# A change to a kernel

A Trainium2 kernel in raw Bass. Each change is traced through the code before it is run; then its result is given, and at the end why.

## The inputs

From the reference program:

~~~python
D_MODEL = 1024
BATCH = 1
SEQ = 1024
DEPTH = 1
DEC_BATCH = 1
DEC_SEQ = 64
PAST_LEN = 2048
CHUNK = 64
N_META = 16
EPS = 1e-6
D_POOL = D_MODEL // 2
POOL_WINDOWS = (2, 4, 8, 16)
N_POOL_GROUPS = len(POOL_WINDOWS)
POOL_GROUP_DIM = D_POOL // N_POOL_GROUPS
POOL_PAD = max(POOL_WINDOWS) - 1
GLA_HEADS = 4
GLA_DK = D_MODEL // 16
GLA_DV = D_MODEL // 8
D_QK = GLA_HEADS * GLA_DK
D_V = GLA_HEADS * GLA_DV
GATE_RANK = 16
GATE_TAU = 16.0
D_MIX = D_POOL + D_V
IN_SPLITS = (D_POOL, D_POOL + D_QK, D_POOL + 2 * D_QK, D_POOL + 2 * D_QK + D_V, D_POOL + 2 * D_QK + 2 * D_V)
D_IN = D_POOL + 2 * D_QK + 2 * D_V + GATE_RANK
N_GROUPS = 4
EXPERTS_PER_GROUP = 8
N_EXPERTS = N_GROUPS * EXPERTS_PER_GROUP
D_EXPERT = D_MODEL // 2
MOE_BLOCK = 128
kernel_name = 'hybrid_pool_gla_hiermoe_stream_step'
_drawn_inputs = setup_inputs
def setup_inputs(seed: int = 0) -> dict:
    key = jax.random.key(seed)
    ks = jax.random.split(key, 24)
    n = lambda i, shape: jax.random.normal(ks[i], shape, jnp.float32)
    return {
        'x_prompt': n(0, (BATCH, SEQ, D_MODEL)),
        'x_sample': n(1, (DEC_BATCH, DEC_SEQ, D_MODEL)),
        'state_pool': n(2, (DEPTH, DEC_BATCH, POOL_PAD, D_POOL)),
        'state_gla': n(3, (DEPTH, DEC_BATCH, GLA_HEADS, GLA_DK, GLA_DV)),
        'meta_tokens': n(4, (N_META, D_MODEL)),
        'norm_mix': 1.0 + 0.02 * n(5, (DEPTH, D_MODEL)),
        'w_in': n(6, (DEPTH, D_MODEL, D_IN)) * D_MODEL ** -0.5,
        'w_gate_up': n(7, (DEPTH, GATE_RANK, D_QK)) * GATE_RANK ** -0.5,
        'b_gate': 0.1 * n(8, (DEPTH, D_QK)),
        'w_pool': n(9, (DEPTH, N_POOL_GROUPS, POOL_GROUP_DIM, POOL_GROUP_DIM)) * POOL_GROUP_DIM ** -0.5,
        'pool_scale': 1.0 + 0.02 * n(10, (DEPTH, D_POOL)),
        'gla_norm': 1.0 + 0.02 * n(11, (DEPTH, D_V)),
        'w_out': n(12, (DEPTH, D_MIX, D_MODEL)) * D_MIX ** -0.5,
        'norm_ffn': 1.0 + 0.02 * n(13, (DEPTH, D_MODEL)),
        'w_router_group': n(14, (DEPTH, D_MODEL, N_GROUPS)) * D_MODEL ** -0.5,
        'b_router_group': 0.01 * n(15, (DEPTH, N_GROUPS)),
        'w_router_expert': n(16, (DEPTH, D_MODEL, N_EXPERTS)) * D_MODEL ** -0.5,
        'b_router_expert': 0.01 * n(17, (DEPTH, N_EXPERTS)),
        'w_expert_gate': n(18, (DEPTH, N_EXPERTS, D_MODEL, D_EXPERT)) * D_MODEL ** -0.5,
        'w_expert_up': n(19, (DEPTH, N_EXPERTS, D_MODEL, D_EXPERT)) * D_MODEL ** -0.5,
        'w_expert_down': n(20, (DEPTH, N_EXPERTS, D_EXPERT, D_MODEL)) * D_EXPERT ** -0.5,
        'norm_final': 1.0 + 0.02 * n(21, (D_MODEL,)),
    }
def setup_inputs(seed=0):
    import zlib
    import numpy as np
    out = dict(_drawn_inputs(seed))
    spreads = {}
    factors = {'gla_norm': 8.667,
     'b_router_group': 64.0,
     'b_router_expert': 5.051,
     'norm_final': 7.523,
     'pool_scale': 5.149,
     'norm_ffn': 2.994}
    for name, (base, spread) in spreads.items():
        noise = np.random.default_rng([zlib.crc32(name.encode()), seed]).standard_normal(out[name].shape)
        drawn = base * np.exp(spread * noise) if base else spread * noise
        out[name] = __import__('jax').numpy.asarray(drawn.astype(out[name].dtype))
    for name, factor in factors.items():
        out[name] = (out[name] * factor).astype(out[name].dtype)
    return out
~~~

## The kernel

This version passes the check below. Parts that the changes do not touch are left out, as marked.

~~~python
from contextlib import ExitStack
import concourse.bass as bass
from concourse import mybir
import numpy as np
F32 = mybir.dt.float32
BF16 = mybir.dt.bfloat16
I32 = mybir.dt.int32
ALU = mybir.AluOpType
ACT = mybir.ActivationFunctionType
AX = mybir.AxisListType
P = 128
D = 1024
KD = D // P
SEQ = 1024
SAMPLE = 64
CHUNK = 64
META = 16
PADS = CHUNK - META
TILES = (SAMPLE + PADS + META + SEQ) // P
# ... lines 20 to 36 left out
NE = GROUPS * PER_GROUP
# ... lines 38 to 40 left out
BLOCK = 96
TOKENS = SAMPLE + META + SEQ
PICKS = 2
EXTRA_PER_E = (TOKENS - 1) // BLOCK
EXTRA = (PICKS * TOKENS - 1) // BLOCK
PICK_ROWS = PICKS * TILES * P
EARLY_ROWS = PICK_ROWS - PICKS * P
OUT_ROWS = [SAMPLE] + [P] * (TILES - 1)
NO_ROW = 4096
# ... lines 50 to 56 stand in the diff
REST = D // 4
REST_AT = [(6, 0), (7, 0), (6, REST)]
# ... lines 59 to 65 stand in the diff
    COL[_n] = (_at, _at + _w)
    _at += _w
N_CONST = _at
def constants():
# ... lines 70 to 72 left out
    def put(name, v):
        c[:, COL[name][0]:COL[name][1]] = v
# ... lines 75 to 78 left out
    put("count_fix", np.concatenate([w / np.minimum(np.arange(META) + 1, w) for w in WINDOWS])[None, :])
    put("iota_block", (SPREAD * (np.arange(BLOCK) % RUN) + np.arange(BLOCK) // RUN)[None, :])
    put("iota_e", np.arange(NE)[None, :])
    put("first_g", GROUPS - np.arange(GROUPS)[None, :])
# ... lines 83 to 88 stand in the diff
    return c
def wait_parted(eng, sem, value, parted):
    eng.wait_ge(sem, value)
    if not isinstance(value, int):
        eng.sem_inc(parted, 1)
class Steps:
    def __init__(self, eng, sem):
        self.eng, self.sem, self.per, self.n, self.base = eng, sem, None, 0, 0
# ... lines 97 to 99 left out
    def __call__(self, ins):
        ins.then_inc(self.sem, 1)
        self.n += 1
    def settle(self):
        self.eng.wait_ge(self.sem, self.base + self.n)
    def then(self, ins):
        self(ins)
        self.settle()
    def end(self):
        assert self.per in (None, self.n)
        self.per = self.n
def build(nc, x_all, state_pool, state_gla, norm_mix, w_in, w_gate_up, b_gate, w_pool, pool_scale, gla_norm, w_out,
# ... lines 112 to 117 stand in the diff
            return ctx.enter_context(nc.sbuf_tensor(name, shape, dt))
        def sem(name):
            return ctx.enter_context(nc.semaphore(name))
# ... lines 121 to 132 left out
        cst = sb("cst", [P, N_CONST])
        def con(name, rows=P):
            return cst[0:rows, COL[name][0]:COL[name][1]]
        ident = con("ident")
# ... lines 137 to 139 left out
        before_bf = sb("before_bf", [P, P], BF16)
        causal_i = sb("causal_i", [P, P], I32)
        g_mix = sb("g_mix", [P, KD])
# ... lines 143 to 150 left out
        ss_own = sb("ss_own", [P, 3])
        b_r_sb = sb("b_r_sb", [P, NL])
        h_all = sb("h_all", [P, TILES, D])
# ... lines 154 to 184 left out
        hs = sb("hs", [P, KD, P])
        hss = sb("hss", [P, 1])
        hnT = sb("hnT", [P, KD, P])
# ... lines 188 to 200 left out
        prod = sb("prod", [P, PICKS, NE])
        prod_e = sb("prod_e", [P, PICKS, NE])
        at_rank = sb("at_rank", [P, PICKS, BLOCK])
        counts = sb("counts", [P, NE])
        token = sb("token", [P, PICKS])
        rk = sb("rk", [P, PICKS])
        rank_all = sb("rank_all", [P, TILES, PICKS])
        e_all = sb("e_all", [P, TILES, PICKS])
        gate_all = sb("gate_all", [P, TILES, PICKS])
        idx_f = sb("idx_f", [BLOCK, NE])
        idx_i = sb("idx_i", [BLOCK, NE], I32)
# ... lines 212 to 226 left out
        rows = [spare[0:BLOCK, 0:D], xs[0:BLOCK, :, :].rearrange("p k n -> p (k n)")]
        rowsT = [xnT[:, :, 0:BLOCK], hnT[:, :, 0:BLOCK]]
        first_bank = (bank[0], bank[5])
        first_sel = gate_work[:, 0, 0, 0:BLOCK]
        sig = mixT[:, 0:3, :].rearrange("p k n -> p (k n)")
        gs = mixT[:, 3:6, :].rearrange("p k n -> p (k n)")
        hid = [osq[:, 0:3, :].rearrange("p k n -> p (k n)"), silu_r[:, 0:3, :].rearrange("p k n -> p (k n)")]
# ... lines 234 to 241 stand in the diff
        x_lo = sb("x_lo", [P, EXTRA])
        x_hi = sb("x_hi", [P, EXTRA])
        x_at = sb("x_at", [P, 4])
        def lot(n):
            return arena[:, n * D:(n + 1) * D]
        y1 = [lot(2 * i) for i in range(TILES)]
# ... lines 248 to 254 stand in the diff
            setup_dve setup_pool w_up_zero z_ready qk_ready ge_ready eb_ready enb_ready edec_ready u_ready er_ready v_ready kz_ready
            osq_ready rs_ready xs_ready hs_ready rexp_ready
            xnT_ready ga_ready cum_ready dec_ready qi_ready ki_ready kdec_ready sums_ready pooled_ready silu_ready
# ... lines 258 to 264 stand in the diff
        g_in = [sem(f"g_in{b}") for b in range(2)]
        u_in = [sem(f"u_in{b}") for b in range(2)]
        d_in = [sem(f"d_in{b}") for b in range(2)]
# ... lines 268 to 274 stand in the diff
        GATE_SMALL, STATE_SMALL, LATE_SMALL = 1 + ZQ, 4, 7
# ... lines 276 to 279 left out
        @block.sync
# ... lines 281 to 287 stand in the diff
            ]
# ... lines 289 to 303 left out
            assert (len(gate_small), len(state_small), len(late_small)) == (GATE_SMALL, STATE_SMALL, LATE_SMALL)
# ... lines 305 to 313 stand in the diff
                load_w_in("w_u_in", U0, Q0)
                for out, src in state_small:
                    sp.dma_start(out, src).then_inc(s["state_small_in"], 16)
                load_w_in("w_r_in", R0, D_IN - ZC)
                sp.dma_start(h_all[:, 1, :], x_tiles[:, 1, :]).then_inc(s["x1_in"], 16)
                load_w_in("w_v_in", V0, R0)
                for out, src in late_small:
# ... lines 321 to 357 stand in the diff
            with sp.If(n_x > 0):
                with sp.Fori(0, EXTRA) as n:
                    with sp.If(n < n_x):
                        e = sp.value_load(steer[0:1, bass.ds(n + 1, 1)], min_val=0, max_val=NE - 1)
                        sp.dma_start(wg[0], w_eg[bass.ds(e * D, D), :].rearrange("(p k) n -> p k n", k=KD)).then_inc(s["x_w"], 16)
                        sp.dma_start(wu[0], w_eu[bass.ds(e * D, D), :].rearrange("(p k) n -> p k n", k=KD)).then_inc(s["x_w"], 16)
                        sp.dma_start(wd[0], w_ed[bass.ds(e * FF, FF), :].rearrange("(k p) n -> p k n", p=P)).then_inc(s["x_w"], 16)
                        wait_parted(sp, s["x_stored"], 16 * n + 16, s["parted"])
# ... lines 366 to 368 left out
            for i in range(TILES):
                for k, y in ((0, y1[i]), (1, y2[i])):
# ... lines 371 to 377 stand in the diff
                    sp.dma_start(y_prompt[(i - 1) * P:i * P, :], y2[i]).then_inc(s["outs_stored"], 16)
            sp.wait_ge(s["outs_stored"], 16 * (2 * PAIRS + 2 + TILES))
        @block.gpsimd
        def _(pool):
# ... lines 382 to 385 left out
            def windows(i, first=False):
                pool.wait_ge(s["u_ready"], i + 1)
                w = HIST + P
                g = s["pool_steps"]
                nc.gpsimd.tensor_tensor(sum2[:, :, 1:w], u_ext[:, :, 1:w], u_ext[:, :, 0:w - 1], ALU.add).then_inc(g, 1)
                pool.wait_ge(g, 3 * i + 1)
                nc.gpsimd.tensor_tensor(sum4[:, 1:, 3:w], sum2[:, 1:, 3:w], sum2[:, 1:, 1:w - 2], ALU.add).then_inc(g, 1)
                pool.wait_ge(g, 3 * i + 2)
# ... lines 394 to 417 stand in the diff
                    wait_parted(pool, ye_stored[b], 16 * t, s["parted"])
                nc.gpsimd.tensor_copy(pick_idx[b][:, :], idx_i[:, bass.ds(e, 1)]).then_inc(s["pick_idx_ready"], 1)
                wait_parted(pool, s["pick_idx_ready"], e + 1, s["parted"])
                wait_parted(pool, s["ye_ready"], YE_STEPS * (e + 1), s["parted"])
                nc.gpsimd.indirect_dma_start(y_dram, bass.IndirectOffsetOnAxis(ap=pick_idx[b][:, :], axis=0), ye[b], None,
                                             bounds_check=PICK_ROWS - 1, oob_is_err=False).then_inc(ye_stored[b], 16)
            pool.wait_ge(s["u_kept"], 2)
            pool.wait_ge(s["pooled_ready"], TILES)
            pool.memset(rows[0], 0.0).then_inc(s["first_rows_zero"], 1)
# ... lines 427 to 449 stand in the diff
            pool.wait_ge(s["pe_eT"], NE)
# ... lines 451 to 462 stand in the diff
        def _(act):
            A = nc.scalar.activation
            front = Steps(act, s["act_front"])
            back = Steps(act, s["act_back"])
            once = Steps(act, s["act_once"])
            final = Steps(act, s["act_fin"])
            def rstd(steps, x, squares, out):
# ... lines 470 to 472 left out
                wait_parted(act, steps.sem, steps.base + steps.n, s["parted"])
            def x_scale(steps, i, first=False):
                x = h_all[:, bass.ds(i, 1), :]
                if not first:
                    wait_parted(act, s["pe_xT"], 2 * i, s["parted"])
# ... lines 478 to 519 left out
            def front_end(i, first=False):
# ... lines 521 to 523 left out
                A(v_sb[:, :], bank[6][:, :], ACT.Copy).then_inc(s["v_ready"], 1)
                act.wait_ge(s["pe_kT"], i + 1)
                A(kz[:, :], bank[2][:, 0:PAIRS * P], ACT.Copy).then_inc(s["kz_ready"], 1)
# ... lines 527 to 529 left out
                for r in range(2):
                    A(osq[:, r::2, :], o_of(r), ACT.Square).then_inc(s["osq_ready"], 1)
            def back_h(j, first=False):
                act.wait_ge(s["h_added"], j + 1)
# ... lines 534 to 539 stand in the diff
                act.wait_ge(s["hs_ready"], j + 1)
                for k in range(PICKS):
                    act.dma_start(hn_dram[bass.ds(j * (PICKS * P) + k * P, P), :], hs[:, :, :].rearrange("p k n -> p (k n)")).then_inc(s["hn_stored"], 16)
            def back_o(j, steps=back):
# ... lines 544 to 546 left out
                A(flat, flat, ACT.Exp, scale=-0.5).then_inc(s["rs_ready"], 1)
            def back_router(j):
                act.wait_ge(s["logits_ready"], j + 1)
                A(eG[:, :], dG[:, :], ACT.Exp, accum_out=rt[:, 8:9]).then_inc(s["rexp_ready"], 1)
                A(rt[:, 9:10], rt[:, 7:8], ACT.Exp).then_inc(s["rexp_ready"], 1)
            def body(i, first=False, last=False, second=False):
                front.begin(i)
                front_z(i, first)
                if not first:
                    back.begin(i - 1)
                    back_o(i - 1)
                if second:
                    scale_w_out(2, KD - 1)
                if not (first or second):
                    back_router(i - 2)
                front_gates(i, first)
                if second:
                    scale_w_out(KD - 1, KD)
                front_u(i, first)
                if first:
                    act.wait_ge(s["x1_in"], 16)
                if second:
                    act.wait_ge(s["x_rest_in"], 16)
                if not last:
                    x_scale(front, i + 1)
                front_r(i, first)
                front_pool(i, first, mixT_last if last else mixT)
                if last:
                    front_end(i)
                    back_o(i, once)
                if not first:
                    back_h(i - 1, second)
                    back.end()
                if not last:
                    front_end(i, first)
                    front.end()
# ... lines 583 to 589 left out
            act.wait_ge(s["setup_dve"], 4)
# ... lines 591 to 593 left out
            act.wait_ge(s["late_small_in"], 16 * LATE_SMALL)
# ... lines 595 to 601 left out
            once.then(A(ss_own[:, 0:1], ss_own[:, 0:1], ACT.Identity, bias=eps[:, 0:1]))
            back_router(j - 1)
# ... lines 604 to 617 stand in the diff
                act.wait_ge(s["pe_g"], e + 1)
                if not (first and b == 0):
                    act.wait_ge(s["hid_ready"], 2 * e)
                A(sig[:, 0:NH], bank[2 + b][:, 0:NH], ACT.Exp, scale=-1.0).then_inc(s["sig_ready"], 1)
                act.wait_ge(s["pe_d"], e + 1)
                if not first:
                    act.wait_ge(ye_stored[b], 16 * t)
                for half in range(2):
                    A(ye[b][:, half * OWN:(half + 1) * OWN], bank[6 + half][0:BLOCK, 0:OWN], ACT.Copy).then_inc(s["ye_ready"], 1)
                for g, (n, c) in enumerate(REST_AT):
                    A(ye[b][g * TG:(g + 1) * TG, 2 * OWN:D], bank[n][BLOCK:P, c:c + REST], ACT.Copy).then_inc(s["ye_ready"], 1)
            act.wait_ge(s["hn_stored"], 16 * PICKS * TILES)
# ... lines 630 to 649 left out
            for i in range(TILES):
# ... lines 651 to 654 left out
                A(fss[0:r, i:i + 1], fss[0:r, i:i + 1], ACT.Exp, scale=-0.5).then_inc(s["frstd_ready"], 1)
        @block.vector
        def _(dve):
# ... lines 658 to 660 left out
            rank = Steps(dve, s["dve_rank"])
            once = Steps(dve, s["dve_once"])
            V.memset(one_dv[:, :], 1.0 / DV).then_inc(s["setup_dve"], 1)
            V.memset(ones_bf[:, :], 1.0).then_inc(s["setup_dve"], 1)
            V.memset(counts[:, :], 0.0).then_inc(s["setup_dve"], 1)
            V.memset(eps[:, :], EPS).then_inc(s["setup_dve"], 1)
# ... lines 667 to 676 stand in the diff
                    dve.wait_ge(s["pe_v"], i)
                for half in range(2):
                    dve.wait_ge(s["pe_xT"], 2 * i + half + 1)
                    k = slice(half * KD // 2, (half + 1) * KD // 2)
                    V.tensor_tensor(xnT[:, k, :], bank[half][:, :].rearrange("p (k n) -> p k n", n=P),
                                    g_mix[:, k].unsqueeze(2).to_broadcast([P, KD // 2, P]), ALU.mult).then_inc(s["xnT_ready"], 1)
# ... lines 683 to 708 left out
            def front_pool(i, first=False):
# ... lines 710 to 717 left out
                for g in range(NG):
                    src = sum2 if g in (0, 2) else sum4
# ... lines 720 to 829 left out
            def back_weights(j):
                dve.wait_ge(s["rexp_ready"], 2 * j + 2)
                rank.then(V.tensor_scalar(rt[:, 4:5], rt[:, 9:10], 1.0, rt[:, 8:9], ALU.add, ALU.mult))
                rank.then(V.reciprocal(rt[:, 5:6], rt[:, 4:5]))
# ... lines 834 to 839 stand in the diff
                rank(V.tensor_tensor(counts[:, :], bank[7][:, 128:128 + NE], counts[:, :], ALU.add))
                Mk = M[:, :, :, :].rearrange("p k g e -> p k (g e)")
                rank(V.tensor_tensor(prod[:, :, :], Mk, R[:, :].unsqueeze(1).to_broadcast([P, PICKS, NE]), ALU.mult))
# ... lines 843 to 854 stand in the diff
                rank(V.tensor_tensor(M_tok[:, :, :], Mk, token[:, :].unsqueeze(2).to_broadcast([P, PICKS, NE]), ALU.mult))
                first_of_tile = rt[:, 10:11]
                rank.then(V.tensor_tensor(first_of_tile, Mk[:, 0, 0:1], Mk[:, 1, 0:1], ALU.add))
                dve.wait_ge(s["pe_rank"], j + 1)
                rank.then(V.tensor_tensor(R[:, :], bank[7][:, 64:64 + NE], counts[:, :], ALU.add))
                V.tensor_scalar(first_sel, con("iota_block"), R[:, 0:1], first_of_tile, ALU.is_equal, ALU.mult).then_inc(s["first_sel_ready"], 1)
                rank(V.tensor_tensor(counts[:, :], bank[7][:, 128:128 + NE], counts[:, :], ALU.add))
                rank.then(V.tensor_tensor(prod[:, :, :], Mk, R[:, :].unsqueeze(1).to_broadcast([P, PICKS, NE]), ALU.mult))
                rank.then(V.tensor_reduce(rk[:, :], prod[:, :, :], AX.X, ALU.add))
                rank(V.tensor_scalar(at_rank[:, 0, :], con("iota_block"), rk[:, 0:1], None, ALU.is_equal))
                V.tensor_scalar(at_rank[:, 1, :], con("iota_block"), rk[:, 1:2], None, ALU.is_equal).then_inc(s["onehot_ready"], 1)
# ... lines 866 to 871 stand in the diff
                V.tensor_tensor(idx_f[:, :], idx_f[:, :], bank[7][0:BLOCK, 192:192 + NE], ALU.add).then_inc(s["idx_added"], 1)
            def body(i, first=False, last=False, second=False, third=False):
                ranking = not (first or second)
                front.begin(i)
                if not first:
                    back.begin(i - 1)
                    back_o(i - 1)
                front_gates(i, first)
                if ranking:
                    rank.begin(i - 2)
                    back_rank(i - 2, third)
                front_decays(i, first)
                if ranking:
                    back_idx(i - 2)
                    back_weights(i - 2)
                if first:
                    dve.wait_ge(s["pe_hist_T"], 1)
                    V.tensor_copy(u_ext[:, :, 0:HIST], bank[7][:, 0:NG * HIST].rearrange("p (g n) -> p g n", g=NG)).then_inc(s["history_in"], 1)
                    dve.wait_ge(s["state_small_in"], 16 * STATE_SMALL)
                    dve.wait_ge(s["history_in"], 1)
                front_pool(i, first)
                front_silu(i)
                if not (first or last):
                    back_h(i - 1)
                    back_turned(i - 1, second)
                if not last:
                    x_turned(i + 1)
                front_gla(i, first)
# ... lines 900 to 906 stand in the diff
            dve.wait_ge(s["late_small_in"], 16 * LATE_SMALL)
            body(1, second=True)
# ... lines 909 to 933 left out
            V.tensor_copy(first_idx[:, :], idx_f[:, 0:1]).then_inc(s["first_idx_ready"], 1)
# ... lines 935 to 940 left out
            def rows_turned(e, b, halves=range(2)):
                for half in halves:
                    if isinstance(e, int) and e == 0 and half == 0:
# ... lines 944 to 949 stand in the diff
                                    g_ffn[:, k].unsqueeze(2).to_broadcast([P, KD // 2, BLOCK]), ALU.mult).then_inc(s["eT_ready"], 1)
# ... lines 951 to 953 left out
            V.tensor_tensor(idx_i[:, :], idx_f[:, :], bank[7][0:BLOCK, 192:192 + NE], ALU.add).then_inc(s["idx_ready"], 1)
# ... lines 955 to 958 left out
            def expert(t, b, last=False):
                e = 2 * t + b
                moe.begin(e)
                dve.wait_ge(s["sig_ready"], e + 1)
# ... lines 963 to 968 left out
                    V.tensor_tensor(hid[b][:, part], bank[4 + half][:, 0:NH // 2], gs[:, part], ALU.mult).then_inc(s["hid_ready"], 1)
# ... lines 970 to 993 left out
                st(V.tensor_tensor(own_x[:, :, :], con("iota_x").unsqueeze(2).to_broadcast([P, EXTRA, NE]),
                                   upto[:, :].unsqueeze(1).to_broadcast([P, EXTRA, NE]), ALU.is_ge))
# ... lines 996 to 1008 left out
            once.then(V.tensor_copy(token[:, :], con("pick")))
# ... lines 1010 to 1014 left out
                st(V.tensor_scalar(x_lo[:, :], con("edge_x"), x_at[:, 0:1], None, ALU.is_le))
                st(V.tensor_scalar(x_hi[:, :], con("edge_x"), float(BLOCK), x_at[:, 0:1], ALU.add, ALU.is_gt))
                st(V.tensor_tensor(x_lo[:, :], x_lo[:, :], x_hi[:, :], ALU.mult))
                st(V.tensor_tensor(x_hi[:, :], x_lo[:, :], con("edge_x"), ALU.mult))
# ... lines 1019 to 1062 left out
                                       op0=ALU.mult, op1=ALU.add).then_inc(s["fin_ready"], 1)
            def normalize(i):
# ... lines 1065 to 1071 stand in the diff
                if i:
                    normalize(i - 1)
            normalize(TILES - 1)
        @block.tensor
        def _(pe):
            mm = nc.tensor.matmul
# ... lines 1078 to 1246 left out
            def body(i, first=False, second=False, last=False):
                ranking = not (first or second)
                proj_z(i, first)
                proj_qk_gate(i, first)
                if ranking:
                    ranks(i - 2)
                proj_u(i, first)
                if first:
                    pe.wait_ge(s["state_small_in"], 16 * STATE_SMALL)
                    turn_history()
                if ranking:
                    mark(i - 2)
                proj_r(i, first)
                if not (first or last):
                    project_out(i - 1)
                    pool_mix(i)
                proj_v(i, 0, 6, first)
                if first or last:
                    pool_mix(i)
                if not (first or last):
                    turn_h(i - 1)
                proj_v(i, 6, KD)
                if not last:
                    if not first:
                        pe.wait_ge(s["hnT_ready"], 2 * i)
                    turn_x(i + 1)
                turn_k(i)
                scores(i)
                chunk_products(i)
                if last:
                    pe.wait_ge(s["mixo_ready"], i)
                    for k in range(KD):
                        out_step(0, k, bank[0], mixT)
                elif not first:
                    router(i - 1)
# ... lines 1282 to 1291 stand in the diff
                body(i)
            body(TILES - 1, last=True)
# ... lines 1294 to 1313 left out
            done.then_inc(s["pe_half_out"], 1)
# ... lines 1315 to 1317 left out
            router_own(1).then_inc(s["pe_router"], 1)
# ... lines 1319 to 1321 left out
                    last = turn(bank[4 + 2 * n][0:HIST, g * P:(g + 1) * P], u_keep[:, n, g, :], P)
            last.then_inc(s["pe_small_T"], 1)
            keep_busy(ROWS_BUSY)
            pe.wait_ge(s["setup_pool"], 3)
            pe.wait_ge(rows_in[0], 16)
            for half in range(2):
                for k in range(4):
                    c = (4 * half + k) * P
                    mm(first_bank[half][:, k * BLOCK:(k + 1) * BLOCK], rows[0][:, c:c + P], ident[0:BLOCK, 0:BLOCK], start=k == 0, stop=False,
                       skip_group_check=True)
# ... lines 1332 to 1334 left out
            pe.wait_ge(s["hs_ready"], TILES)
# ... lines 1336 to 1342 stand in the diff
            last.then_inc(s["pe_eT"], 1)
# ... lines 1344 to 1347 left out
            def turn_rows(e, b, count):
                pe.wait_ge(rows_in[b], count)
                for half in range(2):
                    for k in range(4):
                        c = (4 * half + k) * P
                        last = turn(bank[half][:, k * BLOCK:(k + 1) * BLOCK], rows[b][:, c:c + P], BLOCK)
                last.then_inc(s["pe_eT"], 1)
# ... lines 1355 to 1382 left out
            def expert(t, b, last=False):
                e = 2 * t + b
                first = isinstance(e, int) and e == 0
                pe.wait_ge(s["eT_ready"], 1 if first else 2 * e + 2)
                pe.wait_ge(g_in[b], 16 * t + 16)
                up(bank[2 + b], wg[b], b, first=first).then_inc(s["pe_g"], 1)
                pe.wait_ge(u_in[b], 16 * t + 16)
                if first:
                    pe.wait_ge(s["pool_out_ready"], 2)
                for half in range(2):
                    up(bank[4 + half], wu[b], b, HALVES[half]).then_inc(s["pe_u2"], 1)
                if not last:
                    turn_rows(e + 1, 1 - b, 16 * (t + b) + 16)
                pe.wait_ge(d_in[b], 16 * t + 16)
                pe.wait_ge(s["hid_ready"], 2 * e + 2)
                if not (isinstance(t, int) and e == 0):
                    pe.wait_ge(s["ye_ready"], YE_STEPS * e)
                down(b).then_inc(s["pe_d"], 1)
# ... lines 1401 to 1409 left out
            pe.wait_ge(s["ye_ready"], YE_STEPS * NE)
# ... lines 1411 to 1430 left out
def kernel(**inputs):
# ... lines 1432 to 1435 left out
    pads = np.zeros((PADS, D), np.float32)
# ... lines 1437 to 1470 left out
~~~

## The check

Each version is built for the chip and then run in the instruction-level simulator with its race detector on. The run must end, and the outputs must be finite and agree with the reference within bounds. A version can fail by a data race, a semaphore race, a deadlock, NaN or inf, wrong values, a read of memory that it has not written, or a refusal by the build. The simulator fills memory that was never written with NaN and refuses most reads of bytes that still belong to an earlier tile. The race detector takes semaphore waits and drains, with what follows from them, as order. Queue order serves between TensorE's matmuls and transposes, except in the row-tile case below; on another engine it does not order a compute instruction's write after an earlier compute instruction's read, whatever the distance. It also counts as data races, when nothing orders them, two engines on one PSUM bank and 32-partition quadrant, reads included; two matmuls from different row tiles of one tiling mode into one bank and quadrant; and two Pool instructions in which different Q7 cores both read or both write the same 16 partitions, the cores being counted from each operand's start partition. A wait on an engine's compute instruction covers its earlier compute instructions. Most reads of SBUF or PSUM bytes last written under another tensor's name are refused, padding included.

## Change 1, to the kernel above

~~~diff
--- before.py
+++ after.py
@@ -50,7 +50,7 @@
 SPREAD = 16
 RUN = BLOCK // SPREAD
 BIG = 3.0e38
-START_BUSY, ROWS_BUSY = 36, 44
+START_BUSY, ROWS_BUSY = 54, 44
 TG = 32
 TGS = BLOCK // TG
 OWN = 3 * D // 8
@@ -59,7 +59,7 @@
 assert TGS * TG == BLOCK == P - TG and 2 * OWN + REST == D
 _WIDTHS = [("ident", P), ("keep", PAIRS * P), ("causal", P), ("before", P), ("count_fix", NG * META),
            ("iota_block", BLOCK), ("iota_e", NE), ("first_g", GROUPS), ("first_e", PER_GROUP), ("pick", PICKS),
-           ("valid", 1), ("block_edge", EXTRA_PER_E), ("iota_x", EXTRA), ("edge_x", EXTRA)]
+           ("valid", 1), ("pad_row", 1), ("block_edge", EXTRA_PER_E), ("iota_x", EXTRA), ("edge_x", EXTRA)]
 COL = {}
 _at = 0
 for _n, _w in _WIDTHS:
@@ -83,6 +83,7 @@
     put("first_e", PER_GROUP - np.arange(PER_GROUP)[None, :])
     put("pick", p + P * np.arange(PICKS)[None, :] - NO_ROW)
     put("valid", (p < SAMPLE) | (p >= SAMPLE + PADS))
+    put("pad_row", NO_ROW * (1 - ((p < SAMPLE) | (p >= SAMPLE + PADS))))
     put("block_edge", BLOCK * (1 + np.arange(EXTRA_PER_E))[None, :])
     put("iota_x", np.arange(EXTRA)[None, :])
     put("edge_x", BLOCK * np.arange(EXTRA)[None, :])
@@ -112,6 +113,7 @@
           norm_ffn, w_router, b_router, w_eg, w_eu, w_ed, norm_final, const,
           y_prompt, y_sample, pool_prompt, gla_prompt, pool_sample, gla_sample):
     hn_dram = nc.dram_tensor("hn_rows", (PICK_ROWS, D), F32, kind="Internal").ap()
+    block_dram = nc.dram_tensor("block_rows", (NE * BLOCK, D), F32, kind="Internal").ap()
     y_dram = nc.dram_tensor("pick_rows", (PICK_ROWS, D), F32, kind="Internal").ap()
     with ExitStack() as ctx:
         def sb(name, shape, dt=F32):
@@ -234,8 +236,13 @@
         ye = [v_spare[0:BLOCK, :], hs[0:BLOCK, :, :].rearrange("p k n -> p (k n)")]
         NH = KF * BLOCK
         assert NH <= 3 * P
+        rk_over = sb("rk_over", [P, PICKS])
+        slot_of = sb("slot_of", [P, PICKS])
+        slot_i = sb("slot_i", [P, PICKS], I32)
+        slot_last = sb("slot_last", [P, PICKS], I32)
+        hs_last = hnT
         first_idx = sb("first_idx", [BLOCK, 1], I32)
-        rows_idx = [sb(f"rows_idx{b}", [BLOCK, 1], I32) for b in range(2)]
+        x_rows_idx = sb("x_rows_idx", [BLOCK, 1], I32)
         pick_idx = [sb(f"pick_idx{b}", [BLOCK, 1], I32) for b in range(2)]
         idx_xf = sb("idx_xf", [BLOCK, EXTRA])
         idx_xi = sb("idx_xi", [BLOCK, EXTRA], I32)
@@ -248,7 +255,7 @@
         y2 = [lot(2 * i + 1) for i in range(TILES)]
         g_fin = lot(2 * TILES)
         fss = sb("fss", [P, TILES])
-        names = ("""consts_in gate_small_in state_small_in late_small_in xs_half_ready history_in x0_in x1_in x_rest_in w_z_in w_qk_in w_u_in w_r_in w_v_in
+        names = ("""ident_in consts_in gate_small_in state_small_in late_small_in xs_half_ready history_in x0_in x1_in x_rest_in w_z_in w_qk_in w_u_in w_r_in w_v_in
             w_out_in w_out_scaled hn_stored
             pe_xT pe_z pe_gate pe_qk pe_u pe_r pe_v pe_pool pe_kT pe_scores pe_kv pe_o pe_ones pe_wout pe_hT
             pe_router pe_rank pe_idx first_idx_ready first_sel_ready first_rows_zero pe_half_out pe_own_T pe_first_rows pe_hist_T pe_small_T
@@ -258,7 +265,7 @@
             mixp_ready mixo_ready h_added hnT_ready logits_ready routes_ready onehot_ready sc_ready sB_ready sA_ready idx_added
             u_kept own_added own_rstd_ready s_sample_ready pool_out_ready outs_stored idx_ready slots_ready
             parted dve_front dve_back dve_back_o dve_rank dve_once dve_moe dve_fin act_front act_back act_once act_fin history_kept pool_steps
-            pe_eT pe_g pe_u2 pe_d sig_ready hid_ready eT_ready ye_ready row_idx_ready
+            pe_eT pe_g pe_u2 pe_d sig_ready hid_ready eT_ready ye_ready blocks_zero slot_ready sorted_stored
             x_tab_dve x_tab_pe x_idx_ready x_w x_rows x_pe x_dve x_act x_stored x_pool pick_idx_ready
             fin_ready frstd_ready g_fin_in""").split()
         s = {n: sem(n) for n in names}
@@ -268,7 +275,7 @@
         rows_in = [sem(f"rows_in{b}") for b in range(2)]
         ye_stored = [sem(f"ye_stored{b}") for b in range(2)]
         y_in = [sem(f"y_in{i}") for i in range(TILES)]
-        out_ready = [sem(f"out_ready{i}") for i in range(TILES)]
+        out_ready = sem("out_ready")
         w_in_v = w_in.rearrange("(p k) n -> p k n", k=KD)
         ZQ = 4
         ZC = P // ZQ
@@ -281,7 +288,7 @@
         def _(sp):
             x_tiles = x_all.rearrange("(t p) n -> p t n", p=P)
             sp.dma_start(h_all[:, 0, :], x_tiles[:, 0, :]).then_inc(s["x0_in"], 16)
-            sp.dma_start(cst[:, :], const).then_inc(s["consts_in"], 16)
+            sp.dma_start(ident, const[:, COL["ident"][0]:COL["ident"][1]]).then_inc(s["ident_in"], 16)
             gate_small = [
                 (b_gate_sb[:, :], b_gate.rearrange("(g p) -> p g", p=P)),
                 *[(w_up_sb[q * ZC + ZC - RANK:(q + 1) * ZC, :], w_gate_up) for q in range(ZQ)],
@@ -305,9 +312,10 @@
             def load_w_in(name, a, b):
                 sp.dma_start(w_in_sb[:, :, a:b], w_in_v[:, :, a:b]).then_inc(s[name], 16)
             with nc.allow_non_contiguous_dma("vectors of a few elements per partition"):
-                sp.dma_start(g_mix[:, :], norm_mix.rearrange("(p k) -> p k", k=KD)).then_inc(s["consts_in"], 16)
+                sp.dma_start(g_mix[:, :], norm_mix.rearrange("(p k) -> p k", k=KD)).then_inc(s["ident_in"], 16)
                 load_w_in("w_z_in", D_IN - ZC, D_IN)
                 load_w_in("w_qk_in", Q0, V0)
+                sp.dma_start(cst[:, COL["ident"][1]:], const[:, COL["ident"][1]:]).then_inc(s["consts_in"], 16)
                 sp.wait_ge(s["w_up_zero"], 1)
                 for out, src in gate_small:
                     sp.dma_start(out, src).then_inc(s["gate_small_in"], 16)
@@ -321,37 +329,55 @@
                     sp.dma_start(out, src).then_inc(s["late_small_in"], 16)
             sp.dma_start(w_out_sb, w_out.rearrange("(k p) n -> p k n", p=P)).then_inc(s["w_out_in"], 16)
             sp.dma_start(h_all[:, 2:, :], x_tiles[:, 2:, :]).then_inc(s["x_rest_in"], 16)
+            sp.dma_start(block_dram.rearrange("(a b) n -> a b n", b=PADS),
+                         x_all[SAMPLE:SAMPLE + PADS, :].unsqueeze(0).to_broadcast([NE * BLOCK // PADS, PADS, D])).then_inc(s["blocks_zero"], 16)
             sp.wait_ge(s["s_sample_ready"], 1)
             with nc.allow_non_contiguous_dma("state of the sample"):
                 for p in range(PAIRS):
                     sp.dma_start(gla_sample[2 * p:2 * p + 2].rearrange("h k v -> (h k) v"), s_sample[:, p, :]).then_inc(s["outs_stored"], 16)
-            def load_weights(t, b):
-                e = 2 * t + b
+            def load_gate(e, b):
                 sp.dma_start(wg[b], w_eg[bass.ds(e * D, D), :].rearrange("(p k) n -> p k n", k=KD)).then_inc(g_in[b], 16)
-                if isinstance(t, int) and b == 1:
-                    sp.wait_ge(s["pe_half_out"], 2)
-                    sp.wait_ge(s["hn_stored"], 16 * PICKS * TILES)
-                if not isinstance(t, int):
-                    sp.wait_ge(s["pe_u2"], 2 * (e - 1))
+            def load_up(e, b):
                 sp.dma_start(wu[b], w_eu[bass.ds(e * D, D), :].rearrange("(p k) n -> p k n", k=KD)).then_inc(u_in[b], 16)
-                if isinstance(t, int) and b == 1:
-                    sp.wait_ge(rows_in[1], 16)
-                if not isinstance(t, int):
-                    sp.wait_ge(s["pe_d"], e - 1)
+            def load_down(e, b):
                 sp.dma_start(wd[b], w_ed[bass.ds(e * FF, FF), :].rearrange("(k p) n -> p k n", p=P)).then_inc(d_in[b], 16)
+            def load_rows(e, b):
+                sp.dma_start(rows[b], block_dram[bass.ds(e * BLOCK, BLOCK), :]).then_inc(rows_in[b], 16)
             sp.wait_ge(s["pe_v"], TILES)
-            load_weights(0, 0)
-            load_weights(0, 1)
+            load_gate(0, 0)
+            load_up(0, 0)
+            load_down(0, 0)
+            load_gate(1, 1)
+            sp.wait_ge(s["pe_half_out"], 2)
+            sp.wait_ge(s["hn_stored"], 16 * PICKS * TILES)
+            load_up(1, 1)
+            sp.wait_ge(s["sorted_stored"], 16 * PICKS * TILES)
+            load_rows(1, 1)
+            load_down(1, 1)
             sp.wait_ge(s["sA_ready"], TILES)
             for p in range(PAIRS):
                 sp.dma_start(gla_prompt[2 * p:2 * p + 2].rearrange("h k v -> (h k) v"), sA[:, p, :]).then_inc(s["outs_stored"], 16)
             sp.wait_ge(s["pool_out_ready"], 2)
             sp.dma_start(pool_sample, pool_out[0]).then_inc(s["outs_stored"], 16)
             sp.dma_start(pool_prompt, pool_out[1]).then_inc(s["outs_stored"], 16)
-            with sp.Fori(1, NE // 2) as t:
-                for b in range(2):
-                    sp.wait_ge(s["pe_g"], 2 * t + b - 1)
-                    load_weights(t, b)
+            sp.wait_ge(s["pe_eT"], 1)
+            load_rows(2, 0)
+            def load_expert(t, b, last=False):
+                e = 2 * t + b
+                sp.wait_ge(s["pe_g"], e - 1)
+                load_gate(e, b)
+                sp.wait_ge(s["pe_u2"], 2 * (e - 1))
+                load_up(e, b)
+                if not last:
+                    sp.wait_ge(s["pe_eT"], e)
+                    load_rows(e + 1, 1 - b)
+                sp.wait_ge(s["pe_d"], e - 1)
+                load_down(e, b)
+            with sp.Fori(1, NE // 2 - 1) as t:
+                load_expert(t, 0)
+                load_expert(t, 1)
+            load_expert(NE // 2 - 1, 0)
+            load_expert(NE // 2 - 1, 1, last=True)
             sp.wait_ge(s["slots_ready"], 1)
             n_x = sp.value_load(steer[0:1, 0:1], min_val=0, max_val=EXTRA)
             sp.wait_ge(s["pe_d"], NE)
@@ -371,7 +397,7 @@
                     at_row = (PICKS * i + k) * P
                     sp.dma_start(y[0:OUT_ROWS[i], :], y_dram[at_row:at_row + OUT_ROWS[i], :]).then_inc(y_in[i], 16)
             for i in range(TILES):
-                sp.wait_ge(out_ready[i], 1)
+                sp.wait_ge(out_ready, i + 1)
                 if i == 0:
                     sp.dma_start(y_sample, y2[i][0:SAMPLE, :]).then_inc(s["outs_stored"], 16)
                 else:
@@ -394,24 +420,19 @@
                 nc.gpsimd.tensor_tensor(sum2[:, 2:, 7:w], sum4[:, 2:, 7:w], sum4[:, 2:, 3:w - 4], ALU.add).then_inc(g, 1)
                 pool.wait_ge(g, 3 * i + 3)
                 nc.gpsimd.tensor_tensor(sum4[:, 3:, 15:w], sum2[:, 3:, 15:w], sum2[:, 3:, 7:w - 8], ALU.add).then_inc(s["sums_ready"], 1)
+            def sort(j, index, src):
+                wait_parted(pool, s["slot_ready"], j + 1, s["parted"])
+                for k in range(PICKS):
+                    nc.gpsimd.indirect_dma_start(block_dram, bass.IndirectOffsetOnAxis(ap=index[:, k:k + 1], axis=0),
+                                                 src[:, :, :].rearrange("p k n -> p (k n)"), None,
+                                                 bounds_check=NE * BLOCK - 1, oob_is_err=False).then_inc(s["sorted_stored"], 16)
             pool.wait_ge(s["history_in"], 1)
             windows(0)
-            with pool.Fori(1, TILES) as i:
+            windows(1)
+            pool.wait_ge(s["blocks_zero"], 16)
+            with pool.Fori(2, TILES) as i:
+                sort(i - 2, slot_i, hs)
                 windows(i)
-            def gather(t, b):
-                e = 2 * t + b
-                rows_of = hn_dram
-                if isinstance(t, int) and e == 0:
-                    index = first_idx[:, :]
-                    rows_of = hn_dram[0:EARLY_ROWS, :]
-                elif isinstance(t, int):
-                    index = idx_i[:, e:e + 1]
-                else:
-                    index = rows_idx[b][:, :]
-                    nc.gpsimd.tensor_copy(index, idx_i[:, bass.ds(e, 1)]).then_inc(s["row_idx_ready"], 1)
-                    wait_parted(pool, s["row_idx_ready"], e - 3, s["parted"])
-                nc.gpsimd.indirect_dma_start(rows[b], None, rows_of, bass.IndirectOffsetOnAxis(ap=index, axis=0),
-                                             bounds_check=(EARLY_ROWS if isinstance(t, int) and e == 0 else PICK_ROWS) - 1, oob_is_err=False).then_inc(rows_in[b], 16)
             def scatter(t, b, first=False):
                 e = 2 * t + b
                 if not first:
@@ -427,23 +448,17 @@
             pool.wait_ge(s["first_rows_zero"], 1)
             pool.wait_ge(s["hn_stored"], 16 * PICKS * (TILES - 1))
             pool.wait_ge(s["first_idx_ready"], 1)
-            gather(0, 0)
+            nc.gpsimd.indirect_dma_start(rows[0], None, hn_dram[0:EARLY_ROWS, :], bass.IndirectOffsetOnAxis(ap=first_idx[:, :], axis=0),
+                                         bounds_check=EARLY_ROWS - 1, oob_is_err=False).then_inc(rows_in[0], 16)
+            sort(TILES - 2, slot_i, hs)
+            pool.wait_ge(s["hs_ready"], TILES)
+            sort(TILES - 1, slot_last, hs_last)
             pool.wait_ge(s["idx_ready"], 1)
-            pool.wait_ge(s["hn_stored"], 16 * PICKS * TILES)
-            gather(0, 1)
-            pool.wait_ge(s["pe_eT"], 1)
-            gather(1, 0)
-            pool.wait_ge(s["pe_eT"], 2)
-            gather(1, 1)
             scatter(0, 0, first=True)
             scatter(0, 1, first=True)
-            with pool.Fori(2, NE // 2) as t:
-                for b in range(2):
-                    wait_parted(pool, s["pe_eT"], 2 * t + b - 1, s["parted"])
-                    gather(t, b)
-                    scatter(t - 1, b)
-            for b in range(2):
-                scatter(NE // 2 - 1, b)
+            with pool.Fori(1, NE // 2) as t:
+                scatter(t, 0)
+                scatter(t, 1)
             pool.wait_ge(s["slots_ready"], 1)
             n_x = pool.value_load(steer[0:1, 0:1], min_val=0, max_val=EXTRA)
             pool.wait_ge(s["x_idx_ready"], 1)
@@ -451,12 +466,12 @@
             with pool.If(n_x > 0):
                 with pool.Fori(0, EXTRA) as n:
                     with pool.If(n < n_x):
-                        nc.gpsimd.tensor_copy(rows_idx[0][:, :], idx_xi[:, bass.ds(n, 1)]).then_inc(s["x_pool"], 1)
+                        nc.gpsimd.tensor_copy(x_rows_idx[:, :], idx_xi[:, bass.ds(n, 1)]).then_inc(s["x_pool"], 1)
                         wait_parted(pool, s["x_pool"], n + 1, s["parted"])
-                        nc.gpsimd.indirect_dma_start(rows[0], None, hn_dram, bass.IndirectOffsetOnAxis(ap=rows_idx[0][:, :], axis=0),
+                        nc.gpsimd.indirect_dma_start(rows[0], None, hn_dram, bass.IndirectOffsetOnAxis(ap=x_rows_idx[:, :], axis=0),
                                                      bounds_check=PICK_ROWS - 1, oob_is_err=False).then_inc(s["x_rows"], 16)
                         wait_parted(pool, s["x_act"], (1 + YE_STEPS) * (n + 1), s["parted"])
-                        nc.gpsimd.indirect_dma_start(y_dram, bass.IndirectOffsetOnAxis(ap=rows_idx[0][:, :], axis=0), ye[0], None,
+                        nc.gpsimd.indirect_dma_start(y_dram, bass.IndirectOffsetOnAxis(ap=x_rows_idx[:, :], axis=0), ye[0], None,
                                                      bounds_check=PICK_ROWS - 1, oob_is_err=False).then_inc(s["x_stored"], 16)
                         wait_parted(pool, s["x_stored"], 16 * n + 16, s["parted"])
         @block.scalar
@@ -534,6 +549,7 @@
                 if not first:
                     act.wait_ge(s["pe_hT"], 2 * j)
                     wait_parted(act, s["hn_stored"], 16 * PICKS * j, s["parted"])
+                    wait_parted(act, s["sorted_stored"], 16 * PICKS * j, s["parted"])
                 h = h_all[:, bass.ds(j, 1), :]
                 rstd(back, h.rearrange("p a n -> p (a n)"), hs[:, :, :].rearrange("p k n -> p (k n)"), hss[:, 0:1])
                 A(hs[:, :, :], h.rearrange("t a (p k) -> t (a k) p", k=KD), ACT.Copy, scale=hss[:, 0:1]).then_inc(s["hs_ready"], 1)
@@ -604,14 +620,13 @@
             own_squares(1)
             once.then(A(ss_own[:, 2:3], ss_own[:, 1:2], ACT.Ln, bias=ss_own[:, 0:1]))
             A(ss_own[:, 2:3], ss_own[:, 2:3], ACT.Exp, scale=-0.5).then_inc(s["own_rstd_ready"], 1)
-            act.wait_ge(s["pe_hT"], 2 * j)
-            act.wait_ge(s["hn_stored"], 16 * PICKS * j)
+            act.wait_ge(s["pe_router"], TILES)
             act.wait_ge(s["own_rstd_ready"], 1)
-            A(hs[:, :, :], h_all[:, j:j + 1, :].rearrange("t a (p k) -> t (a k) p", k=KD), ACT.Copy, scale=ss_own[:, 2:3]).then_inc(s["hs_ready"], 1)
+            A(hs_last[:, :, :], h_all[:, j:j + 1, :].rearrange("t a (p k) -> t (a k) p", k=KD), ACT.Copy, scale=ss_own[:, 2:3]).then_inc(s["hs_ready"], 1)
             act.wait_ge(s["hs_ready"], j + 1)
             for k in range(PICKS):
                 at_row = (PICKS * j + k) * P
-                act.dma_start(hn_dram[at_row:at_row + P, :], hs[:, :, :].rearrange("p k n -> p (k n)")).then_inc(s["hn_stored"], 16)
+                act.dma_start(hn_dram[at_row:at_row + P, :], hs_last[:, :, :].rearrange("p k n -> p (k n)")).then_inc(s["hn_stored"], 16)
             back_router(j)
             def expert(t, b, first=False):
                 e = 2 * t + b
@@ -667,10 +682,6 @@
             dve.wait_ge(s["act_once"], 3)
             V.tensor_scalar(xs[:, KD // 2:, :], h_all[:, 0, :].rearrange("t (p k) -> t k p", k=KD)[:, KD // 2:, :], xss[:, 0:1], None,
                             ALU.mult).then_inc(s["xs_half_ready"], 1)
-            dve.wait_ge(s["consts_in"], 32)
-            V.tensor_copy(before_bf[:, :], con("before")).then_inc(s["setup_dve"], 1)
-            V.tensor_copy(causal_i[:, :], con("causal")).then_inc(s["setup_dve"], 1)
-            V.tensor_copy(token[:, :], con("pick")).then_inc(s["setup_dve"], 1)
             V.memset(idx_f[:, :], float(NO_ROW)).then_inc(s["idx_added"], 1)
             def x_turned(i, first=False):
                 if not first:
@@ -834,6 +845,12 @@
                 gates = gate_all[:, bass.ds(j, 1), :].rearrange("p a k -> p (a k)")
                 rank(V.tensor_copy(gates[:, 0:1], rt[:, 5:6]))
                 rank(V.tensor_tensor(gates[:, 1:2], rt[:, 5:6], rt[:, 9:10], ALU.mult))
+            def block_slots(e_of, out, pads=None):
+                rank.then(V.tensor_scalar(rk_over[:, :], rk[:, :], float(BLOCK), float(NO_ROW), ALU.is_ge, ALU.mult))
+                if pads is not None:
+                    once.then(V.tensor_scalar(rk_over[:, :], rk_over[:, :], pads, None, ALU.add))
+                rank.then(V.scalar_tensor_tensor(out=slot_of[:, :], in0=e_of, scalar=float(BLOCK), in1=rk[:, :], op0=ALU.mult, op1=ALU.add))
+                V.tensor_tensor(out[:, :], slot_of[:, :], rk_over[:, :], ALU.add).then_inc(s["slot_ready"], 1)
             def back_rank(j, first=False):
                 dve.wait_ge(s["pe_rank"], j + 1)
                 rank.then(V.tensor_tensor(R[:, :], bank[7][:, 64:64 + NE], counts[:, :], ALU.add))
@@ -843,12 +860,16 @@
                 rank.then(V.tensor_tensor(prod_e[:, :, :], Mk, con("iota_e").unsqueeze(1).to_broadcast([P, PICKS, NE]), ALU.mult))
                 rank.then(V.tensor_reduce(rk[:, :], prod[:, :, :], AX.X, ALU.add))
                 rank(V.tensor_copy(rank_all[:, bass.ds(j, 1), :].rearrange("p a k -> p (a k)"), rk[:, :]))
-                rank(V.tensor_reduce(e_all[:, bass.ds(j, 1), :].rearrange("p a k -> p (a k)"), prod_e[:, :, :], AX.X, ALU.add))
+                e_of = e_all[:, bass.ds(j, 1), :].rearrange("p a k -> p (a k)")
+                rank(V.tensor_reduce(e_of, prod_e[:, :, :], AX.X, ALU.add))
                 if not first:
                     dve.wait_ge(s["pe_idx"], j)
                 for k in range(PICKS):
                     rank(V.tensor_scalar(at_rank[:, k, :], con("iota_block"), rk[:, k:k + 1], None, ALU.is_equal))
                 V.tensor_tensor(M_tok[:, :, :], Mk, token[:, :].unsqueeze(2).to_broadcast([P, PICKS, NE]), ALU.mult).then_inc(s["onehot_ready"], 1)
+                if not first:
+                    dve.wait_ge(s["sorted_stored"], 16 * PICKS * j)
+                block_slots(e_of, slot_i, con("pad_row") if first else None)
             def last_rank(j):
                 Mk = M[:, :, :, :].rearrange("p k g e -> p k (g e)")
                 dve.wait_ge(s["pe_idx"], j)
@@ -866,6 +887,7 @@
                 rank(V.tensor_tensor(prod_e[:, :, :], Mk, con("iota_e").unsqueeze(1).to_broadcast([P, PICKS, NE]), ALU.mult))
                 rank.then(V.tensor_copy(rank_all[:, j, :], rk[:, :]))
                 rank.then(V.tensor_reduce(e_all[:, j, :], prod_e[:, :, :], AX.X, ALU.add))
+                block_slots(e_all[:, j, :], slot_last)
             def back_idx(j):
                 dve.wait_ge(s["pe_idx"], j + 1)
                 rank(V.tensor_scalar(token[:, :], token[:, :], float(PICKS * P), None, ALU.add))
@@ -900,7 +922,12 @@
                 front_state(i, first)
                 if not (first or last):
                     back_route(i - 1, second)
+            dve.wait_ge(s["ident_in"], 32)
             x_turned(0, True)
+            dve.wait_ge(s["consts_in"], 16)
+            V.tensor_copy(before_bf[:, :], con("before")).then_inc(s["setup_dve"], 1)
+            V.tensor_copy(causal_i[:, :], con("causal")).then_inc(s["setup_dve"], 1)
+            V.tensor_copy(token[:, :], con("pick")).then_inc(s["setup_dve"], 1)
             dve.wait_ge(s["gate_small_in"], 16 * GATE_SMALL)
             body(0, first=True)
             front.per = front.n
@@ -944,6 +971,9 @@
                         dve.wait_ge(s["pe_first_rows"], 1)
                     else:
                         dve.wait_ge(s["pe_eT"], e + 1)
+                    if isinstance(e, int) and e == 1 and half == 0:
+                        dve.wait_ge(s["hn_stored"], 16 * PICKS * TILES)
+                        dve.wait_ge(s["sorted_stored"], 16 * PICKS * TILES)
                     k = slice(half * KD // 2, (half + 1) * KD // 2)
                     got = first_bank[half] if isinstance(e, int) and e == 0 else bank[half]
                     V.tensor_tensor(rowsT[b][:, k, :], got[:, 0:4 * BLOCK].rearrange("p (k n) -> p k n", n=BLOCK),
@@ -1065,7 +1095,7 @@
                 dve.wait_ge(s["frstd_ready"], i + 1)
                 r = OUT_ROWS[i]
                 V.scalar_tensor_tensor(out=y2[i][0:r, :], in0=y1[i][0:r, :], scalar=fss[0:r, i:i + 1], in1=g_fin[0:r, :],
-                                       op0=ALU.mult, op1=ALU.mult).then_inc(out_ready[i], 1)
+                                       op0=ALU.mult, op1=ALU.mult).then_inc(out_ready, 1)
             dve.wait_ge(s["g_fin_in"], 16)
             for i in range(TILES):
                 combine(i)
@@ -1282,10 +1312,10 @@
                 outputs(i, first)
             pe.wait_ge(s["setup_dve"], 2)
             keep_busy(START_BUSY)
-            pe.wait_ge(s["consts_in"], 32)
+            pe.wait_ge(s["ident_in"], 32)
             turn_x(0, True)
+            body(0, first=True)
             pe.wait_ge(s["setup_dve"], 7)
-            body(0, first=True)
             pe.wait_ge(s["late_small_in"], 16 * LATE_SMALL)
             body(1, second=True)
             with pe.Fori(2, TILES - 1) as i:
@@ -1336,7 +1366,7 @@
             pe.wait_ge(s["first_sel_ready"], 1)
             for half in range(2):
                 for k in range(4):
-                    last = mm(first_bank[half][:, k * BLOCK:(k + 1) * BLOCK], hs[:, 4 * half + k, :], first_sel, start=False, stop=True,
+                    last = mm(first_bank[half][:, k * BLOCK:(k + 1) * BLOCK], hs_last[:, 4 * half + k, :], first_sel, start=False, stop=True,
                               skip_group_check=True)
                 if half == 0:
                     last.then_inc(s["pe_first_rows"], 1)
~~~

### Trace

1. Hunks in order.
- START_BUSY goes from 36 to 54. A const column "pad_row" is added, 4096 on partitions 64..111.
- A DRAM tensor block_dram [3072, 1024] is added.
- rk_over, slot_of, slot_i, slot_last and x_rows_idx are added; hs_last aliases hnT; rows_idx goes.
- Semaphores ident_in, blocks_zero, slot_ready and sorted_stored are added; row_idx_ready goes; out_ready becomes one semaphore.
- SP splits the const load, fills block_dram from the pad rows, and loads rows for experts 1..31 from block_dram.
- Pool gets `sort`, and gathers only for expert 0 and the extra blocks.
- ACT adds a sorted_stored wait, and its last tile goes to hs_last.
- DVE adds block_slots, moves three setup copies, and adds waits at e == 1.
- PE waits for ident_in first, and for setup_dve 7 after body(0).

2. Const split. ident_in gets 16 from ident and 16 from g_mix, and both DVE and PE wait for 32. The remaining columns are a disjoint slice; consts_in now reaches 16, and DVE waits for 16 before the copies of "before", "causal" and "pick". setup_dve is 4 memsets plus 3 copies = 7, so PE's wait can be met. Any other users of consts_in would be in omitted lines, as PE's operands in body(0) are. The printed part closes on `dve.wait_ge(s["consts_in"], 16)`.

3. Filling block_dram. NE*BLOCK/PADS = 3072/48 = 64 copies of 48 rows. The source is x_all rows 64..111, and `pads = np.zeros((PADS, D))` supplies zeros. Are the sorts ordered after it? `pool.wait_ge(s["blocks_zero"], 16)` stands before the loop, so every row is written before any sort or load.

4. The sort pipeline. In DVE body(2), back_rank(0) increments slot_ready to 1. Pool at i=2 runs sort(0), then windows(2). DVE needs windows(2) only in front_pool, after back_rank(0), so there is no cycle. ACT back_h(1) in body 2 waits for sorted_stored 32, which is sort(0), so hs still held tile 0 when read. A middle trip, i=5: sort(3) reads hs of tile 3, and back_h(4) waits for 128 = 32*4. slot_i: back_rank(j) waits for 32*j before block_slots. Sort j cannot be issued before slot_ready j+1, so a later DMA cannot fill the count. Last: sort(7) uses slot_i and hs, sort(8) uses slot_last and hs_last; the total is 288, the value SP waits for.

5. Could reusing rk_over race with the previous block's final read? That read ends with slot_ready, not a rank step. The following `rank.then` settles on a later DVE instruction, which covers it. With pads the extra step goes on `once`, so rank.n is equal on every trip.

6. hs_last = hnT. ACT waits for pe_router 9 before writing it, so the router's reads of hnT are over. rowsT[1] overwrites hnT at e == 1, after the waits for hn_stored 288, sorted_stored 288 and pe_eT 2. The pe_eT wait also covers PE's first_sel matmuls on hs_last. ye[1] lies in hs; ACT writes it after pe_d 2, which needs rows_in[1], itself loaded after sorted_stored 288. These accesses are ordered.

7. SP's expert loop. load_rows(2,0) waits for pe_eT 1: rows[0] has been consumed. At t=1, b=0, e=2: pe_g 1, pe_u2 2, pe_eT 2, then rows(3) into rows[1], then pe_d 1. PE reaches pe_eT 2 inside expert 0, so this ends. A middle trip, e=16: pe_eT 16 comes from turn_rows(15), inside expert 14. At t=15, b=0, rows(31) is loaded, and b=1 skips. rows_in[0]: the gather gives 16, expert 2 gives 32; PE waits 16*(t+b)+16 = 32 for e+1 = 2. The counts agree.

8. Slots. `slot_of = e*96 + rk`, plus 4096 when rk ≥ 96, exceeds 3071, so the bounds check drops it. Padding tokens in tile 0 get pad_row 4096 and are dropped as well. Ranks within one expert are distinct, so no slot is written twice. All values are small integers, exact in fp32, and the int32 output holds them.

9. Does row i of a block then belong to the token the scatter assigns to row i? The scatter still reads `idx_i[:, bass.ds(e, 1)]` into pick_idx and sends ye[b] row i to y_dram at that index. idx_i comes from at_rank: `V.tensor_scalar(at_rank[:, k, :], con("iota_block"), rk[:, k:k + 1], None, ALU.is_equal)`. Column i is therefore set for the token whose rank equals iota_block[i]. The constant is `SPREAD * (np.arange(BLOCK) % RUN) + np.arange(BLOCK) // RUN` with SPREAD 16 and RUN 96//16 = 6. So i=0 gives 0, i=1 gives 16, i=2 gives 32, i=5 gives 80, i=6 gives 1, i=95 gives 95. Index row 1 names the token of rank 16.

10. On the input side, sort writes the token of rank rk to block row e*96 + rk, unpermuted. SP loads `rows[b], block_dram[bass.ds(e * BLOCK, BLOCK), :]`, with partition i holding block row i, so partition 1 holds the token of rank 1. Its expert output goes to the y_dram row of the rank-16 token. The two orders differ for almost every i.

11. Could an omitted line of the expert path undo the permutation? turn_rows transposes row i to column i. Expert 0 shares the same up, down and scatter, yet its rows come from a gather by first_idx, a copy of `idx_f[:, 0:1]`, in idx order, and from first_sel with iota_block. The path after the rows therefore must keep row i at row i; it cannot also unpermute for experts 1..31. The block_slots code is fully printed and does not map rk through the inverse.

12. Size of the effect. 2*1088 picks over 32 experts average 68 rows, so nearly all rows of 31 experts go to the wrong token. An index row naming a real token may get a zero block row (rank position beyond the count), and the result is then zero. Every y_dram row a valid token reads is still written, since idx_i is unchanged, so the data stay finite. combine multiplies these wrong rows by gates and adds them to h.

13. Remaining places. The extra blocks gather and scatter with the same x_rows_idx, so they agree with themselves. out_ready is incremented by DVE in tile order, and SP waits for i+1. idx_ready is awaited before the first scatter's copy.

14. Weighing. The synchronization that is printed closes. The certain fault is the row order: block rows by plain rank against scatter indices by the permuted iota_block. The run should end with finite y_prompt and y_sample that disagree with the reference. A leftover wait on consts_in in an omitted line is the only earlier competitor, and nothing printed shows one.

Verdict before the run: it gives wrong values (chance of passing: 4 in 100).

### Result

The version failed with a semaphore race.

~~~text
SemaphoreRace: Activation (I-811) increments semaphore 117:hn_stored from 256 to 272 and is not ordered after Pool (I-355)'s wait for it >= 256, which can be met by Activation (I-791) (incremented it to 240), Activation (I-792) (incremented it to 256) and also by Activation (I-792) (incremented it to 256) and this update: on hardware the wait may pass after either.
~~~

## Trying a fix

Pool (I-355) waits for hn_stored >= 256, 16*PICKS*(TILES-1), before gathering expert 0. Activation's I-791 and I-792 bring the count to 240 and 256: tile 7's two stores. I-811 is the first store from hs_last, tile 8, taking it to 272. Change 1 removed act.wait_ge(s["hn_stored"], 16 * PICKS * j) with the move out of hs. But that wait also kept tile 8's increments behind the 256 counted ones; without it they can fill the count while a tile-7 store is in flight. It must return before the two stores; a Pool wait cannot supply this. sorted_stored has its chain through back_rank and slot_ready. Separately, steps 9 and 10 rightly find block rows in plain rank but indices spread by 16; SPREAD = 1 makes iota_block plain.

~~~diff
--- before.py
+++ after.py
@@ -48,5 +48,5 @@
 OUT_ROWS = [SAMPLE] + [P] * (TILES - 1)
 NO_ROW = 4096
-SPREAD = 16
+SPREAD = 1
 RUN = BLOCK // SPREAD
 BIG = 3.0e38
@@ -622,4 +622,5 @@
             A(ss_own[:, 2:3], ss_own[:, 2:3], ACT.Exp, scale=-0.5).then_inc(s["own_rstd_ready"], 1)
             act.wait_ge(s["pe_router"], TILES)
+            act.wait_ge(s["hn_stored"], 16 * PICKS * j)
             act.wait_ge(s["own_rstd_ready"], 1)
             A(hs_last[:, :, :], h_all[:, j:j + 1, :].rearrange("t a (p k) -> t (a k) p", k=KD), ACT.Copy, scale=ss_own[:, 2:3]).then_inc(s["hs_ready"], 1)
~~~

Tile 8's stores now follow all 256 counted increments, so the Pool wait has one meaning; the awaited stores are already issued, so no cycle arises. With SPREAD 1, RUN is 96 and iota_block[i] is i, matching slot_of and keeping expert 0 consistent. Left-out uses of SPREAD or RUN, and likely reuse of memory under wd[1] or early constant reads, could still reveal another fault. Chance of passing: 73 in 100.

The patched version stopped with an error in the simulator.

~~~text
RuntimeError: Attempt to update semaphore #236 rows_in0 but it's being used by a software dma
~~~

### A second try, on top of the first

The hn_stored race no longer shows. The first try fell short elsewhere: the message is a simulator stop that the race had hidden. Semaphore #236, rows_in0, is held by a software DMA when something else updates it. Pool's indirect gather for expert 0 increments rows_in[0], and change 1 lets SP's load_rows(2, 0) and later even experts increment it too; before, Pool's gather alone did. For this semaphore, trace step 7 checked only the counts. The repair gives the gather its own semaphore, first_rows_in, awaited by PE before the first turn. rows_in[0] then reaches 16 for expert 2 and 32 for expert 4, so turn_rows needs 16*t+16 for either b, not 16*(t+b)+16. Of the other printed DMA semaphores, rows_in[1] is SP's alone, while sorted_stored, x_rows, x_stored and ye_stored are Pool's.

~~~diff
--- before.py
+++ after.py
@@ -266,5 +266,5 @@
             u_kept own_added own_rstd_ready s_sample_ready pool_out_ready outs_stored idx_ready slots_ready
             parted dve_front dve_back dve_back_o dve_rank dve_once dve_moe dve_fin act_front act_back act_once act_fin history_kept pool_steps
-            pe_eT pe_g pe_u2 pe_d sig_ready hid_ready eT_ready ye_ready blocks_zero slot_ready sorted_stored
+            pe_eT pe_g pe_u2 pe_d sig_ready hid_ready eT_ready ye_ready blocks_zero slot_ready sorted_stored first_rows_in
             x_tab_dve x_tab_pe x_idx_ready x_w x_rows x_pe x_dve x_act x_stored x_pool pick_idx_ready
             fin_ready frstd_ready g_fin_in""").split()
@@ -450,5 +450,5 @@
             pool.wait_ge(s["first_idx_ready"], 1)
             nc.gpsimd.indirect_dma_start(rows[0], None, hn_dram[0:EARLY_ROWS, :], bass.IndirectOffsetOnAxis(ap=first_idx[:, :], axis=0),
-                                         bounds_check=EARLY_ROWS - 1, oob_is_err=False).then_inc(rows_in[0], 16)
+                                         bounds_check=EARLY_ROWS - 1, oob_is_err=False).then_inc(s["first_rows_in"], 16)
             sort(TILES - 2, slot_i, hs)
             pool.wait_ge(s["hs_ready"], TILES)
@@ -1355,5 +1355,5 @@
             keep_busy(ROWS_BUSY)
             pe.wait_ge(s["setup_pool"], 3)
-            pe.wait_ge(rows_in[0], 16)
+            pe.wait_ge(s["first_rows_in"], 16)
             for half in range(2):
                 for k in range(4):
@@ -1424,5 +1424,5 @@
                     up(bank[4 + half], wu[b], b, HALVES[half]).then_inc(s["pe_u2"], 1)
                 if not last:
-                    turn_rows(e + 1, 1 - b, 16 * (t + b) + 16)
+                    turn_rows(e + 1, 1 - b, 16 * t + 16)
                 pe.wait_ge(d_in[b], 16 * t + 16)
                 pe.wait_ge(s["hid_ready"], 2 * e + 2)
~~~

SP alone now increments rows_in[0], and Pool alone first_rows_in. Expert 2's load still waits for pe_eT 1, which follows PE's wait for the gather, so rows[0] stays ordered. For t=0, b=1 the count is 16, met by load_rows(2, 0). One semaphore is added where out_ready gave up eight. Later trips and the final values are unproven, and a left-out wait on rows_in[0] would upset the counts. Chance of passing: 77 in 100.

The patched version passed the check.

The pass bears out the two semaphore repairs and the plain row order together, not on a chip; `SPREAD = 1` did not run alone. The patch removes both reported faults and gives up the spread order, which also served expert 0. The first try's "a Pool wait cannot supply this" is false: Pool waiting for `16 * PICKS * TILES` would count every increment, though it gives up gathering ahead of the last tile's stores.

## Why change 1 failed

An increment that a wait did not count is safe when it is ordered after the wait or after the increments counted. Before the change, ACT's wait gave the second order. The Trainium skill's page "DMA: Bandwidth & Descriptors" gives the reason: with DMAs in flight on one semaphore, a later one's early engine increments can fill an earlier one's count. A chip would be exposed too: the gather could read rows of tile 7 that have not landed. How often is not run.

The second stop has another rule, which the simulator enforces: a semaphore that a software DMA is using may not be updated by something else. The wait for `pe_eT` already put expert 2's load after the gather's increments, so the counts were right, and no run shows whether a chip would go wrong there.

The trace in hindsight. Step 1 reduced the ACT hunk to "its last tile goes to hs_last" and dropped its two removed waits. Step 6 then tested the reuse of the `hnT` and `hs` buffers, and step 14 declared that "The synchronization that is printed closes". The assumption was that a wait guarding the `hs` overwrite protected nothing else. Listing every wait on `hn_stored` would have shown Pool's threshold and two later increments that nothing held back. Step 14's claims that the run should end and that a leftover wait on `consts_in` is "the only earlier competitor" are false too: the race and the second stop both lie in printed lines, and each ends the run before its values are compared.

Step 7 added the gather's 16 to SP's and found that "The counts agree", without asking whether one semaphore may serve both issuers.

Steps 9 to 11 found the row order at fault. No run reported it: the first stopped at the race, and the patched version carries `SPREAD = 1`. The printed lines support the finding, but no run tested it alone.

Step 12's average is miscounted: TOKENS is 64 + 16 + 1024 = 1104, so it is 69 rows, not 68.

To carry over. When a buffer move makes a wait on a DMA semaphore look needless, list every other engine's wait on that semaphore below its final count, and check that the later DMAs' increments are still ordered after the increments that the wait counts, or after the wait itself. When a load moves to another engine, check also which engines' DMAs now update its semaphore.
